# Weight limb splitting moved from quarter tiles to half tiles, with the first projection's splits placed explicitly in the modulation loop

A Trainium2 kernel in Tile, reviewed for correctness before it was run.

## The reference

~~~python
import jax, jax.numpy as jnp
from jax import lax
import numpy as np
D_MODEL = 2048
BATCH = 1
SEQ = 256
DEPTH = 1
GRID_W = 64
CTX_LEN = 256
EPS = 1e-6
MLA_HEADS = 8
MLA_NOPE = 128
MLA_ROPE = 64
MLA_V = 128
MLA_Q_RANK = 512
MLA_KV_RANK = 512
MLA_SCALE = (MLA_NOPE + MLA_ROPE) ** -0.5
ROPE_BASE = 10000.0
NA_HEADS = 4
NA_HEAD_DIM = 128
NA_KH = 8
NA_KW = 16
NA_SCALE = NA_HEAD_DIM ** -0.5
FN_GROUPS = 4
FN_CH = 128
MLA_WIDTH = MLA_HEADS * MLA_V
NA_WIDTH = NA_HEADS * NA_HEAD_DIM
FN_WIDTH = FN_GROUPS * FN_CH
MIX_WIDTH = MLA_WIDTH + NA_WIDTH + FN_WIDTH
IN_SPLITS = (MLA_Q_RANK, MLA_KV_RANK, MLA_ROPE, NA_WIDTH, NA_WIDTH, NA_WIDTH, FN_WIDTH)
IN_COLS = sum(IN_SPLITS)
D_FF = 5632
CONV_W = 3
Q_BLOCK = 128
kernel_name = 'hybrid_mla_natten_fnet_convffn_prefix'
def rmsnorm(x, g):
    xf = x.astype(jnp.float32)
    y = xf * lax.rsqrt(jnp.mean(xf * xf, axis=-1, keepdims=True) + EPS)
    return (y * g.astype(jnp.float32)).astype(x.dtype)
def split_columns(u):
    offs = np.cumsum(IN_SPLITS)[:-1].tolist()
    return jnp.split(u, offs, axis=-1)
def axial_angles(rows, cols):
    n = MLA_ROPE // 4
    freqs = ROPE_BASE ** (-jnp.arange(n, dtype=jnp.float32) / n)
    ang_r = rows.astype(jnp.float32)[:, None, None] * freqs
    ang_c = cols.astype(jnp.float32)[:, None, None] * freqs
    return ang_r, ang_c
def rotate(x, ang):
    n = x.shape[-1] // 2
    x1, x2 = x[..., :n], x[..., n:]
    cos, sin = jnp.cos(ang).astype(x.dtype), jnp.sin(ang).astype(x.dtype)
    return jnp.concatenate([x1 * cos - x2 * sin, x2 * cos + x1 * sin], axis=-1)
def axial_rope(x, ang_r, ang_c):
    h = x.shape[-1] // 2
    return jnp.concatenate([rotate(x[..., :h], ang_r), rotate(x[..., h:], ang_c)], axis=-1)
def mla_qkv(c_q, c_kv, k_r, g_q, w_uq, g_kv, w_ukv, angles):
    B, L, _ = c_q.shape
    q = (rmsnorm(c_q, g_q) @ w_uq).reshape(B, L, MLA_HEADS, MLA_NOPE + MLA_ROPE)
    kv = (rmsnorm(c_kv, g_kv) @ w_ukv).reshape(B, L, MLA_HEADS, MLA_NOPE + MLA_V)
    q_nope, q_rope = q[..., :MLA_NOPE], q[..., MLA_NOPE:]
    k_nope, v = kv[..., :MLA_NOPE], kv[..., MLA_NOPE:]
    k_rope = k_r[:, :, None, :]
    if angles is not None:
        q_rope = axial_rope(q_rope, *angles)
        k_rope = axial_rope(k_rope, *angles)
    q = jnp.concatenate([q_nope, q_rope], axis=-1)
    k = jnp.concatenate([k_nope, jnp.broadcast_to(k_rope, (B, L, MLA_HEADS, MLA_ROPE))], axis=-1)
    return q, k, v
def blocked_attention(q, k, v, scale):
    B, L, H, dq = q.shape
    dv = v.shape[-1]
    nb = L // Q_BLOCK
    qb = q.reshape(B, nb, Q_BLOCK, H, dq).transpose(1, 0, 2, 3, 4)
    def one_block(qi):
        s = jnp.einsum('bqhd,bkhd->bhqk', qi, k, preferred_element_type=jnp.float32) * scale
        p = jax.nn.softmax(s, axis=-1).astype(v.dtype)
        return jnp.einsum('bhqk,bkhd->bqhd', p, v)
    o = lax.map(one_block, qb)
    return o.transpose(1, 0, 2, 3, 4).reshape(B, L, H * dv)
def neighborhood_attention(q, k, v, k_ctx, v_ctx, rpb):
    B, S, H, d = q.shape
    rows = S // GRID_W
    kh = min(NA_KH, rows)
    qg = q.reshape(B, rows, GRID_W, H, d)
    kg = k.reshape(B, rows, GRID_W, H, d)
    vg = v.reshape(B, rows, GRID_W, H, d)
    w_idx = jnp.arange(GRID_W)
    col_start = jnp.clip(w_idx - NA_KW // 2, 0, GRID_W - NA_KW)
    col_idx = col_start[:, None] + jnp.arange(NA_KW)
    rel_col = col_idx - w_idx[:, None] + (NA_KW - 1)
    nwin = kh * NA_KW
    def one_row(r):
        rs = jnp.clip(r - kh // 2, 0, rows - kh)
        q_r = lax.dynamic_index_in_dim(qg, r, axis=1, keepdims=False)
        k_rows = lax.dynamic_slice_in_dim(kg, rs, kh, axis=1)
        v_rows = lax.dynamic_slice_in_dim(vg, rs, kh, axis=1)
        k_win = k_rows[:, :, col_idx]
        v_win = v_rows[:, :, col_idx]
        rel_row = rs + jnp.arange(kh) - r + (NA_KH - 1)
        bias = rpb[:, rel_row[None, :, None], rel_col[:, None, :]]
        s_win = jnp.einsum('bwhd,bawjhd->bhwaj', q_r, k_win, preferred_element_type=jnp.float32) * NA_SCALE
        s_win = s_win + bias.astype(jnp.float32)
        s_ctx = jnp.einsum('bwhd,bchd->bhwc', q_r, k_ctx, preferred_element_type=jnp.float32) * NA_SCALE
        s = jnp.concatenate([s_win.reshape(B, H, GRID_W, nwin), s_ctx], axis=-1)
        p = jax.nn.softmax(s, axis=-1).astype(v.dtype)
        p_win = p[..., :nwin].reshape(B, H, GRID_W, kh, NA_KW)
        p_ctx = p[..., nwin:]
        return (jnp.einsum('bhwaj,bawjhd->bwhd', p_win, v_win)
                + jnp.einsum('bhwc,bchd->bwhd', p_ctx, v_ctx))
    o = lax.map(one_row, jnp.arange(rows))
    return o.transpose(1, 0, 2, 3, 4).reshape(B, S, H * d)
def fourier_mix(f, w_fnet):
    B, L, _ = f.shape
    fg = f.reshape(B, L, FN_GROUPS, FN_CH).astype(jnp.float32)
    spec = jnp.fft.fft2(fg, axes=(1, 3), norm='ortho').real.astype(f.dtype)
    return jnp.einsum('blgc,gcd->blgd', spec, w_fnet).reshape(B, L, FN_WIDTH)
def conv_ffn(h, w_up, conv_w, conv_b, w_down):
    L = h.shape[1]
    u = h @ w_up
    up = jnp.pad(u, ((0, 0), (CONV_W // 2, CONV_W // 2), (0, 0)))
    u = sum(up[:, j:j + L] * conv_w[j] for j in range(CONV_W)) + conv_b
    gate, val = jnp.split(u, 2, axis=-1)
    return (jax.nn.silu(gate) * val) @ w_down
def heads(t, n_heads):
    B, L, _ = t.shape
    return t.reshape(B, L, n_heads, -1)
def setup_inputs(seed: int = 0) -> dict:
    key = jax.random.key(seed)
    ks = jax.random.split(key, 24)
    D = D_MODEL
    def nrm(k, shape, scale):
        return jax.random.normal(k, shape, jnp.float32) * scale
    return {
        'x': nrm(ks[0], (BATCH, SEQ, D), 1.0),
        'c': nrm(ks[1], (BATCH, D), 1.0),
        'ctx': nrm(ks[2], (BATCH, CTX_LEN, D), 1.0),
        'c_ctx': nrm(ks[3], (D,), 1.0),
        'w_mod': nrm(ks[4], (DEPTH, D, 6 * D), D ** -0.5),
        'b_mod': nrm(ks[5], (DEPTH, 6 * D), 0.02),
        'g_attn': 1.0 + nrm(ks[6], (DEPTH, D), 0.02),
        'g_ffn': 1.0 + nrm(ks[7], (DEPTH, D), 0.02),
        'w_in': nrm(ks[8], (DEPTH, D, IN_COLS), D ** -0.5),
        'g_q': 1.0 + nrm(ks[9], (DEPTH, MLA_Q_RANK), 0.02),
        'w_uq': nrm(ks[10], (DEPTH, MLA_Q_RANK, MLA_HEADS * (MLA_NOPE + MLA_ROPE)), MLA_Q_RANK ** -0.5),
        'g_kv': 1.0 + nrm(ks[11], (DEPTH, MLA_KV_RANK), 0.02),
        'w_ukv': nrm(ks[12], (DEPTH, MLA_KV_RANK, MLA_HEADS * (MLA_NOPE + MLA_V)), MLA_KV_RANK ** -0.5),
        'na_rpb': nrm(ks[13], (DEPTH, NA_HEADS, 2 * NA_KH - 1, 2 * NA_KW - 1), 0.1),
        'w_fnet': nrm(ks[14], (DEPTH, FN_GROUPS, FN_CH, FN_CH), FN_CH ** -0.5),
        'w_out': nrm(ks[15], (DEPTH, MIX_WIDTH, D), MIX_WIDTH ** -0.5),
        'w_up': nrm(ks[16], (DEPTH, D, 2 * D_FF), D ** -0.5),
        'conv_w': nrm(ks[17], (DEPTH, CONV_W, 2 * D_FF), CONV_W ** -0.5),
        'conv_b': nrm(ks[18], (DEPTH, 2 * D_FF), 0.02),
        'w_down': nrm(ks[19], (DEPTH, D_FF, D), D_FF ** -0.5),
        'g_final': 1.0 + nrm(ks[20], (D,), 0.02),
    }
def reference(x, c, ctx, c_ctx, w_mod, b_mod, g_attn, g_ffn, w_in, g_q, w_uq, g_kv, w_ukv,
              na_rpb, w_fnet, w_out, w_up, conv_w, conv_b, w_down, g_final):
    S = x.shape[1]
    pos = jnp.arange(S)
    angles = axial_angles(pos // GRID_W, pos % GRID_W)
    xc = ctx
    mod_in = jax.nn.silu(c)
    modc_in = jax.nn.silu(c_ctx)
    for l in range(DEPTH):
        ctx_out = l < DEPTH - 1
        sh1, sc1, gt1, sh2, sc2, gt2 = jnp.split((mod_in @ w_mod[l] + b_mod[l])[:, None, :], 6, axis=-1)
        csh1, csc1, cgt1, csh2, csc2, cgt2 = jnp.split(modc_in @ w_mod[l] + b_mod[l], 6, axis=-1)
        h = rmsnorm(x, g_attn[l]) * (1 + sc1) + sh1
        hc = rmsnorm(xc, g_attn[l]) * (1 + csc1) + csh1
        cq, ckv, kr, qn, kn, vn, f = split_columns(h @ w_in[l])
        cq_c, ckv_c, kr_c, qn_c, kn_c, vn_c, f_c = split_columns(hc @ w_in[l])
        q_m, k_m, v_m = mla_qkv(cq, ckv, kr, g_q[l], w_uq[l], g_kv[l], w_ukv[l], angles)
        q_mc, k_mc, v_mc = mla_qkv(cq_c, ckv_c, kr_c, g_q[l], w_uq[l], g_kv[l], w_ukv[l], None)
        o_mla = blocked_attention(q_m, jnp.concatenate([k_m, k_mc], axis=1),
                                  jnp.concatenate([v_m, v_mc], axis=1), MLA_SCALE)
        kn_c, vn_c = heads(kn_c, NA_HEADS), heads(vn_c, NA_HEADS)
        o_na = neighborhood_attention(heads(qn, NA_HEADS), heads(kn, NA_HEADS), heads(vn, NA_HEADS),
                                      kn_c, vn_c, na_rpb[l])
        o_fn = fourier_mix(f, w_fnet[l])
        x = x + gt1 * (jnp.concatenate([o_mla, o_na, o_fn], axis=-1) @ w_out[l])
        if ctx_out:
            o_mla_c = blocked_attention(q_mc, k_mc, v_mc, MLA_SCALE)
            o_na_c = blocked_attention(heads(qn_c, NA_HEADS), kn_c, vn_c, NA_SCALE)
            o_fn_c = fourier_mix(f_c, w_fnet[l])
            xc = xc + cgt1 * (jnp.concatenate([o_mla_c, o_na_c, o_fn_c], axis=-1) @ w_out[l])
        h2 = rmsnorm(x, g_ffn[l]) * (1 + sc2) + sh2
        x = x + gt2 * conv_ffn(h2, w_up[l], conv_w[l], conv_b[l], w_down[l])
        if ctx_out:
            h2c = rmsnorm(xc, g_ffn[l]) * (1 + csc2) + csh2
            xc = xc + cgt2 * conv_ffn(h2c, w_up[l], conv_w[l], conv_b[l], w_down[l])
    return rmsnorm(x, g_final)
_drawn_inputs = setup_inputs
def setup_inputs(seed=0):
    import zlib
    import numpy as np
    out = dict(_drawn_inputs(seed))
    spreads = {}
    factors = {'g_attn': 8.0,
     'g_ffn': 3.832,
     'g_q': 8.0,
     'g_kv': 8.0,
     'na_rpb': 8.0,
     'conv_b': 4.87,
     'g_final': 2.891}
    for name, (base, spread) in spreads.items():
        noise = np.random.default_rng([zlib.crc32(name.encode()), seed]).standard_normal(out[name].shape)
        drawn = base * np.exp(spread * noise) if base else spread * noise
        out[name] = __import__('jax').numpy.asarray(drawn.astype(out[name].dtype))
    for name, factor in factors.items():
        out[name] = (out[name] * factor).astype(out[name].dtype)
    return out
~~~

## The kernel before

This version passed the check below.

Parts that the change does not touch are left out, as marked.

~~~python
from contextlib import ExitStack
import concourse.bass as bass
import concourse.tile as tile
from concourse import mybir
from concourse._compat import with_exitstack
F32 = mybir.dt.float32
F32R = mybir.dt.float32r
AF = mybir.ActivationFunctionType
ALU = mybir.AluOpType
AX = mybir.AxisListType
PSUM = bass.MemoryType.PSUM
P = 128
D = 2048
KT = 16
SEQ = 256
CTX = 256
EPS = 1e-6
MLA_SCALE = 192 ** -0.5
NA_SCALE = 128 ** -0.5
NEG = -1.0e30
N_FF = 44
DMA_AHEAD = 2
M2_LAG = 3
SUM_LAG = 6
CQ_AT = (3, 4, 5)
N_A, G1_CUT = 7, 2
UP_FIRST = 2
UP_PLAIN = 8
H_AT = 2
LOOK_A = 2
LOOK_O = 4
RATES = dict(A=0.17, V=0.45, B=0.2, NA=0.16, F=0.135, FN=0.464, MLA=0.292, O=0.226, UP=0.132, DN=0.428)
SWAP16 = [(i + 16) % 32 for i in range(32)]
def _columns(*parts):
    at, o = {}, 0
    for n, w in parts:
        at[n] = (o, o + w)
        o += w
    return at, o
SM, SM_W = _columns(("ident", 128), ("c1", 16), ("gq", 4), ("gkv", 4), ("gffn", 16), ("bsh2", 16), ("bsc2", 16),
                    ("conv", 352))
SA, SA_W = _columns(("c2", 32), ("bm1", 64), ("ga", 32))
@with_exitstack
def block_kernel(ctx: ExitStack, tc: tile.TileContext, a, out):
    nc = tc.nc
    act, dve, pe, pool, sync = nc.scalar, nc.vector, nc.tensor, nc.gpsimd, nc.sync
    const = ctx.enter_context(tc.tile_pool(name="const", bufs=1))
    sp = ctx.enter_context(tc.tile_pool(name="sp", bufs=1))
    pp = ctx.enter_context(tc.tile_pool(name="pp", bufs=1, space=PSUM))
    cnt = [0]
    def nm(s):
        cnt[0] += 1
        return f"{s}_{cnt[0]}"
    def b8(shape, dt=F32, s="b8"):
        return sp.tile(shape, dt, tag="b8", bufs=12, name=nm(s))
    def h8(shape, dt=F32, s="h8"):
        return sp.tile(shape, dt, tag="h8", bufs=4, name=nm(s))
    def b2(shape=(P, 512), dt=F32, s="b2"):
        return sp.tile(list(shape), dt, tag="b2", bufs=5, name=nm(s))
    def b1(shape=(P, 256), dt=F32, s="b1"):
        return sp.tile(list(shape), dt, tag="b1", bufs=4, name=nm(s))
    def tiny(w, s="ty"):
        return sp.tile([P, w], F32, tag=f"ty{8 if w <= 8 else 32}", bufs=16 if w <= 8 else 3, name=nm(s))
    def bank(s="ps"):
        return pp.tile([P, 512], F32, tag="ps", bufs=8, name=nm(s))
    sm = const.tile([P, SM_W], F32, name="sm")
    sa = sp.tile([P, SA_W], F32, tag="wm2", bufs=4, name="sa")
    act.dma_start(sa, a["small_a"])
    def smv(n):
        return sm[:, SM[n][0] : SM[n][1]] if n in SM else sa[:, SA[n][0] : SA[n][1]]
    ident = smv("ident")
    rope = const.tile([P, 2, SEQ], F32, name="rope")
    ones_r = const.tile([P, P], F32R, name="ones_r")
    dve.memset(ones_r.bitcast(F32), 1.0)
    ones = ones_r.bitcast(F32)
    mhalf = const.tile([P, 8], F32, name="mhalf")
    dve.memset(mhalf, -0.5)
    idt = const.tile([P, P], F32, name="idt")
    pool.affine_select(idt, ones, [[1, P]], ALU.is_equal, 0.0, base=0, channel_multiplier=-1)
    cs = sp.tile([P, KT, 32], F32, tag="acc", bufs=3, name="cs")
    dve.memset(cs, 0.0)
    act.activation(cs[:, :, 0:2], smv("c2").rearrange("p (k j) -> p k j", j=2), AF.Silu)
    c1 = const.tile([P, KT], F32, name="c1")
    def rstd(dst, ssq, n):
        w = ssq.shape[-1]
        v = tiny(w, "v")
        dve.tensor_scalar(v, ssq, 1.0 / n, EPS, ALU.mult, ALU.add)
        pool.tensor_tensor(dst, v, mhalf[:, :w], ALU.pow)
    def mm3(ps, lH, lL, rH, rL, first, last, skip=False):
        pe.matmul(ps, lH, rH, start=first, stop=False, skip_group_check=skip)
        pe.matmul(ps, lH, rL, start=False, stop=False, skip_group_check=skip)
        ins = pe.matmul(ps, lL, rH, start=False, stop=last, skip_group_check=skip).ins
        paced(3 * rH.shape[-1])
        return ins
    def paced(n):
        pace[1] += pace[0] * n * 0.427e-3
        if pace[1] >= 1:
            pace[1] -= 1
            fill()
    def split(H, L, src, scale=None):
        if scale is None:
            act.copy(H, src)
            return dve.tensor_tensor(L, src, H.bitcast(F32), ALU.subtract).ins
        else:
            act.activation(H, src, AF.Identity, bias=0.0, scale=scale)
            return dve.scalar_tensor_tensor(L, src, scale, H.bitcast(F32), ALU.mult, ALU.subtract).ins
    order = []
    for g in range(KT):
        order += [("m", g, 0), ("m", g, 1)] + [("A", g // 2)] * (1 - g % 2)
    order += [("V", i) for i in range(4)] + [("B", i) for i in range(2)]
    for j in range(6):
        order += [("B", 2 + j)] * (j < 4) + [("B", 6 + i) for i in range(3) if CQ_AT[i] == j]
    order += [("B", 9)] + [("F", i) for i in range(4)]
    order += [("uq", 0), ("uk", 0), ("uv", 0), ("uq", 1), ("uk", 1), ("uq", 2), ("uk", 2), ("uq", 3), ("uk", 3), ("uv", 1)]
    order += [("o", i) for i in range(16)]
    chunks = [(0, 16), (16, 12), (28, 8), (36, 8)]
    for lo, n in chunks:
        order += [("u", 2 * j + s) for j in range(lo, lo + n) for s in range(2)]
        order += [("d", (lo // 4 + q) * 4 + nb) for nb in range(4) for q in range(n // 4)]
    src = {"m": ("wm1", 2048), "A": ("wA", 1792), "V": ("wV", 2048), "B": ("wB", 2048), "F": ("wF", 2048),
           "uq": ("uq", 1536), "uk": ("uk", 1024), "uv": ("uv", 2048), "o": ("wo", 2048), "u": ("wup", 2048),
           "d": ("wdn", 2048)}
    raws, hls, late_half = {}, {}, []
    recent, last_split, last_dma = [None], [None], [None]
    pace = [0.0, 0.0]
    look = [4]
    ahead = [DMA_AHEAD]
    first_up = [("u", n) for n in range(2 * UP_FIRST)]
    quarters = []
    for key in order:
        if key == first_up[0]:
            quarters += [(k, i) for i in range(4) for k in first_up]
        elif key[0] != "m" and key not in first_up:
            quarters += [(key, i) for i in range(4)]
    lo, n = chunks[-1]
    kept = [("d", (lo // 4 + q) * 4 + 3) for q in range(n // 4 - 1)]
    st = [0, 0]
    def quarter(key):
        if key in kept:
            return b8([P, 2, 512], F32R, s="hk")
        return sp.tile([P, 2, 512], F32R, tag="hl", bufs=6, name=nm("hl"))
    def emit_dma(upto):
        while st[0] <= min(upto, len(order) - 1):
            key = order[st[0]]
            name, w = src[key[0]]
            idx = key[1] * 2 + key[2] if key[0] == "m" else key[1]
            raw = b8([P, 2048], s="raw")
            if key[0] == "A":
                sync.dma_start(raw[:, : w // 2], a[name][idx, :, : w // 2])
                late_half.append((raw[:, w // 2 : w], a[name][idx, :, w // 2 :]))
            else:
                last_dma[0] = sync.dma_start(raw[:, :w], a[name][idx]).ins
                if late_half and key[0] == "m" and key[2] == 1:
                    sync.dma_start(*late_half.pop())
            raws[key] = raw
            st[0] += 1
    def raw_tile(key, ahead):
        emit_dma(order.index(key) + ahead)
        return raws.pop(key)
    def take(key, i):
        n = quarters.index((key, i))
        while st[1] <= min(n + look[0], len(quarters) - 1):
            k, q = quarters[st[1]]
            if st[1] > n and order[order.index(k) - 1][0] == "m" and q == 0:
                break
            emit_dma(order.index(k) + ahead[0])
            o, hs = (896 * (q // 2) + 512 * (q % 2), 512 - 128 * (q % 2)) if k[0] == "A" else (
                q * src[k[0]][1] // 4, src[k[0]][1] // 4)
            t = quarter(k)
            with ExitStack() as held:
                if k == ("A", 0):
                    for made in x_made if q < 2 else (hx_made[-1], hmade[-1]):
                        held.enter_context(tc.issue_after(made))
                ins = split(t[:, 0, :hs], t[:, 1, :hs], raws[k][:, o : o + hs])
            hls[k, q] = recent[0] = t
            last_split[0] = ins
            if q == 3:
                raws.pop(k)
            st[1] += 1
        return hls.pop((key, i))
    def take4(key):
        return [take(key, i) for i in range(4)]
    b2v = const.tile([P, 2, KT], F32, name="b2v")
    gates = {}
    KIND = ("g", "sh", "sc", "g")
    M2 = [(blk, kt) for blk in (0, 1, 4, 5, 2, 3, 6, 7) for kt in range(KT)]
    m2 = {"dma": 0, "acc": 0, "t": {}, "due": None, "age": 0}
    def m2_dma(n):
        if m2["dma"] >= len(M2):
            return
        with ExitStack() as held:
            if m2["dma"] < 4 or m2["dma"] >= 96:
                hold = pool.tensor_copy(tiny(1, "hold"), recent[0][:, 1, 0:1].bitcast(F32)).ins
                held.enter_context(tc.issue_after(hold))
            for i in range(m2["dma"], min(m2["dma"] + n, len(M2))):
                blk, kt = M2[i]
                w = sp.tile([P, 1024], F32, tag="wm2", bufs=4, name=nm("wm2"))
                pool.dma_start(w, a["wm2"][blk * 16 + kt])
                m2["t"][i] = w
        m2["dma"] = min(m2["dma"] + n, len(M2))
    def m2_acc(flush=False):
        with tc.issue_after(last_split[0]):
            while m2["acc"] < m2["dma"] - (0 if flush else M2_LAG):
                i = m2["acc"]
                blk, kt = M2[i]
                w = m2["t"].pop(i)
                if kt == 0:
                    m2["a"] = sp.tile([P, 1024], F32, tag="acc", bufs=3, name=nm("acc"))
                    dve.tensor_scalar(m2["a"], w, c1[:, 0:1], None, ALU.mult)
                else:
                    dve.scalar_tensor_tensor(m2["a"], w, c1[:, kt : kt + 1], m2["a"], ALU.mult, ALU.add)
                m2["acc"] += 1
                if kt == KT - 1:
                    m2_end(blk, m2["a"])
    def m2_end(blk, acc):
# ... lines 216 to 218 left out
        H, L = [sp.tile([P, 1024], F32R, tag="acc", bufs=3, name=nm("acl")) for _ in range(2)]
        split(H, L, acc)
        m2["due"], m2["age"] = (blk, (H, L)), 0
    def m2_sum(now=False):
# ... lines 223 to 226 left out
        if KIND[blk // 2] != "g":
            ps = bank()
            for j in range(8):
                pe.matmul(ps[:, 2 * j : 2 * j + 2], v[:, j * P : (j + 1) * P], ones[:, 0:2], start=True, stop=True)
            o = "sh sc".split().index(KIND[blk // 2])
            dve.tensor_copy(b2v[:, o, 8 * (blk % 2) : 8 * (blk % 2) + 8],
                            ps[:, 0:16].rearrange("p (j o) -> p j o", o=2)[:, :, 0])
            return
        if blk % 2 == 0:
            gates[blk // 6] = b8([P, D], s="gate")
            sync.dma_start(gates[blk // 6], a["bgate"][blk // 6 : blk // 6 + 1, :].broadcast_to((P, D)))
        for h in range(2):
# ... lines 239 to 244 left out
    def fill():
        m2_sum()
        m2_acc(m2["dma"] == len(M2))
        m2_dma(1)
    def fill_to(n):
        while m2["acc"] < n:
            fill()
        m2_sum(True)
    xT = [b8([P, 4, 512], s="xT") for _ in range(4)]
    ssrx = const.tile([P, 16], F32, name="ssrx")
    ssx, sst, rx = ssrx[:, 0:8], ssrx[:, 8:12], ssrx[:, 12:16]
    xt = []
    for t in range(4):
        x_ = h8([P, D], s="x")
        for h in range(2):
            sync.dma_start(x_[:, h * 1024 : (h + 1) * 1024],
                           (a["x"] if t < 2 else a["ctx"])[(t % 2) * P : (t % 2 + 1) * P, h * 1024 : (h + 1) * 1024])
        xt.append(x_)
    emit_dma(order.index(("m", 1, 1)))
    hmade, hx_made, g1_last, m_mm, x_made = [], [], [], [], []
    def x_in():
        for t in range(4):
            for h in range(2):
                junk = sp.tile([P, 1024], F32, tag="acc", bufs=3, name=nm("junk"))
                last = act.activation(junk, xt[t][:, h * 1024 : (h + 1) * 1024], AF.Square,
                                      accum_out=ssx[:, 2 * t + h : 2 * t + h + 1]).ins
                for m in (2 * h, 2 * h + 1):
                    ps = bank()
                    for k in range(4):
                        kt = 4 * m + k
                        pe.transpose(ps[:, k * P : (k + 1) * P], xt[t][:, kt * P : (kt + 1) * P], idt)
                    copied = dve.tensor_copy(xT[m][:, :, t * P : (t + 1) * P], ps.rearrange("p (k q) -> p k q", k=4)).ins
        x_made.extend([last, copied])
        with tc.issue_after(last):
            act.dma_start(sm, a["small"])
    rxb = b2(s="rxb")
    def x_rms():
        sv = ssx.rearrange("p (t h) -> p t h", h=2)
        with tc.issue_after(x_made[1]):
            dve.tensor_tensor(sst, sv[:, :, 0], sv[:, :, 1], ALU.add)
        rstd(rx, sst, D)
        dgs = b2(s="dgx")
        r = dve.tensor_tensor(dgs.rearrange("p (t q) -> p t q", t=4),
                              idt.rearrange("p (o q) -> p o q", o=1).broadcast_to((P, 4, P)),
                              rx.rearrange("p (t o) -> p t o", o=1).broadcast_to((P, 4, P)), ALU.mult)
        x_made[1] = r.ins
        ps = bank()
        with tc.issue_after(m_mm[0]):
            x_made.append(pe.matmul(ps, ones, dgs, start=True, stop=True).ins)
        x_made[0] = act.copy(rxb, ps).ins
    hx, hc = [None] * 4, [None] * 4
    wt = {}
    bm1 = smv("bm1").rearrange("p (g s j) -> p g s j", g=KT, s=2)
    ga = smv("ga").rearrange("p (g j) -> p g j", g=KT)
    ms = bank("ms")
    def mod1_mm(g):
        with ExitStack() as held:
            if g:
                held.enter_context(tc.issue_after(g1_last[-1]))
            for q in range(2):
                w = raw_tile(("m", g, q), 6)
                w = w.rearrange("p (k n) -> p k n", k=8)
                for k in range(8):
                    r = 32 * (k % 4)
                    ins = pe.matmul(ms[r : r + 32, 0:256], cs[:, 8 * q + k, :], w[:, k, :], start=(q == 0 and k < 4),
                                    stop=(q == 1 and k >= 4), tile_position=(0, r)).ins
                m_mm.append(ins)
        sb = b1(s="part")
        act.copy(sb, ms[:, 0:256])
        return sb
    def mod1_h(kt, sb):
        with ExitStack() as held:
            for made in g1_last[-1:] if kt else x_made[1:]:
                held.enter_context(tc.issue_after(made))
            for s in range(2):
                pe.transpose(ms[:, 256 + s * P : 256 + (s + 1) * P], sb[:, s * P : (s + 1) * P], idt)
            t = tiny(4, "mt")
            tv = t.rearrange("p (s j) -> p s j", s=2)
            quarters_ = ms[:, 256:512].rearrange("p (s r c) -> p s c r", s=2, r=4)[:, :, 0:2, :]
            dve.tensor_reduce(tv, quarters_, AX.X, ALU.add)
        dve.tensor_tensor(tv, tv, bm1[:, kt], ALU.add)
        dve.scalar_tensor_tensor(tv[:, 1], tv[:, 1], 1.0, ga[:, kt], ALU.add, ALU.mult)
        m = kt // 4
        xk = xT[m][:, kt % 4, :]
        with ExitStack() as held:
            if kt:
                held.enter_context(tc.issue_after(hmade[-1]))
            dve.tensor_tensor(xk, xk, rxb, ALU.mult)
        if hx[m] is None:
            hx[m] = h8([P, 2, 4, SEQ], F32R, s="hx")
            hc[m] = b8([P, 2, 4, SEQ], F32R, s="hc")
        for j, hh in enumerate((hx, hc)):
            xs = xT[m][:, kt % 4, j * SEQ : (j + 1) * SEQ]
            A, B = tv[:, 1, j : j + 1], tv[:, 0, j : j + 1]
            H, L = hh[m][:, 0, kt % 4, :], hh[m][:, 1, kt % 4, :]
            h32 = b1(s="h32")
            hmade.append(dve.tensor_scalar(h32, xs, A, B, ALU.mult, ALU.add).ins)
            hx_made.append(act.activation(H, xs, AF.Identity, bias=B, scale=A).ins)
            dve.tensor_tensor(L, h32, H.bitcast(F32), ALU.subtract)
    def hsl(hh, kt, lo=0, n=SEQ):
        t = hh[kt // 4]
        return t[:, 0, kt % 4, lo : lo + n], t[:, 1, kt % 4, lo : lo + n]
    def g1(kt, tiles):
        for i in tiles:
            if i in (0, 4):
                wt["A"] = take(("A", kt // 2), 2 * (kt % 2) + i // 4)
            w, c0 = wt["A"], (i % 4) * P
            lH, lL = w[:, 0, c0 : c0 + P], w[:, 1, c0 : c0 + P]
            mm3(accs[i][:, :SEQ], lH, lL, *hsl(hx, kt), first=(kt == 0), last=(kt == KT - 1), skip=True)
            g1_last.append(mm3(accs[i][:, SEQ:], lH, lL, *hsl(hc, kt), first=False, last=(kt == KT - 1), skip=True))
    x_in()
    sb0 = mod1_mm(0)
    x_rms()
    accs = [bank(f"g1_{i}") for i in range(N_A)]
    for g in range(KT):
        if g == 0:
            mod1_h(0, sb0)
            continue
        if g == 1:
            g1(0, range(0, 4))
            with tc.issue_after(hx_made[-1]):
                act.dma_start(rope, a["rope"])
                act.activation(c1, smv("c1"), AF.Silu)
            pace[0] = RATES["A"]
        sb = mod1_mm(g)
        n = 5 if g == 1 else G1_CUT
        g1(g - 1, range(4 if g == 1 else 0, n))
        mod1_h(g, sb)
        g1(g - 1, range(n, N_A))
    g1(KT - 1, range(N_A))
    knH, knL = b8([P, 4, 512], F32R, s="knH"), b8([P, 4, 512], F32R, s="knL")
    ckv = b8([P, 4, 512], s="ckv")
    def ckv_evac(i, ps):
        act.copy(ckv[:, i, :], ps)
    for i in range(4):
        split(knH[:, i, :], knL[:, i, :], accs[i])
    for i in range(3):
        ckv_evac(i, accs[4 + i])
    def proj_T(key, ps, both, part=None):
        for kt in range(*((0, KT), (0, KT // 2), (KT // 2, KT))[0 if part is None else part + 1]):
            k = kt % 4
            if k == 0:
                t = take(key, kt // 4)
            lH, lL = t[:, 0, k * P : (k + 1) * P], t[:, 1, k * P : (k + 1) * P]
            mm3(ps[:, :SEQ], lH, lL, *hsl(hx, kt), first=(kt == 0), last=(kt == KT - 1), skip=True)
            if both:
                mm3(ps[:, SEQ:], lH, lL, *hsl(hc, kt), first=False, last=(kt == KT - 1), skip=True)
    def proj_N(kind, toks):
        pss = [bank() for _ in toks]
        for q in range(4):
            for k in range(4):
                kt = 4 * q + k
                t = take((kind, q), k)
                rH, rL = t[:, 0, :], t[:, 1, :]
                for ps, (hh, tt) in zip(pss, toks):
                    lH, lL = hsl(hh, kt, tt * P, P)
                    mm3(ps, lH, lL, rH, rL, kt == 0, kt == KT - 1)
        return pss
    pace[0] = RATES["V"]
    vnH, vnL = b8([P, 4, 512], F32R, s="vnH"), b8([P, 4, 512], F32R, s="vnL")
    for i, ps in enumerate(proj_N("V", [(hx, 0), (hx, 1), (hc, 0), (hc, 1)])):
        split(vnH[:, i, :], vnL[:, i, :], ps)
    pace[0] = RATES["B"]
    ps = bank()
    proj_T(("B", 0), ps, True)
    ckv_evac(3, ps)
    krH = const.tile([P, 512], F32R, name="krH")
    krL = const.tile([P, 512], F32R, name="krL")
# ... lines 413 to 420 left out
    def qr_limbs(q):
        def limbs(src):
            for i, hs in enumerate(halves):
                act.copy(q[hs, i, 2, :], src[hs])
            for i, hs in enumerate(halves):
                dve.tensor_tensor(q[halves[1 - i], i, 2, :], src[hs], q[hs, i, 2, :].bitcast(F32), ALU.subtract)
        return limbs
    ps = bank()
    proj_T(("B", 1), ps, True)
    rope_T(ps[:, :SEQ], lambda r: split(krH[:, :SEQ], krL[:, :SEQ], r))
    split(krH[:, SEQ:], krL[:, SEQ:], ps[:, SEQ:])
    def kv_rms():
        ssk = b2(s="ssk")
# ... lines 434 to 448 left out
    def kv_norm(dgs):
        ps = bank()
        pe.matmul(ps, ones, dgs, start=True, stop=True)
        kvH, kvL = b8([P, 4, 512], F32R, s="kvH"), b8([P, 4, 512], F32R, s="kvL")
        gkv = smv("gkv")
        for i in range(4):
            dve.scalar_tensor_tensor(ckv[:, i, :], ckv[:, i, :], gkv[:, i : i + 1], ps, ALU.mult, ALU.mult)
            split(kvH[:, i, :], kvL[:, i, :], ckv[:, i, :])
        return kvH, kvL
    mix = [None] * 4
    def mixt(m):
        if mix[m] is None:
            mix[m] = b8([P, 2, 4, SEQ], F32R, s="mix")
        return mix[m]
    def softmax(S, e, scale_ap=None):
        mx, total, inv = tiny(1, "mx"), tiny(1, "sm"), tiny(1, "rs")
        dve.tensor_reduce(mx, S, AX.X, ALU.max)
        if scale_ap is None:
            dve.tensor_scalar(mx, mx, -1.0, None, ALU.mult)
        else:
            dve.tensor_scalar(mx, mx, scale_ap, -1.0, ALU.mult, ALU.mult)
        act.activation(e, S, AF.Exp, bias=mx, scale=1.0 if scale_ap is None else scale_ap, accum_out=total)
        dve.reciprocal(inv, total)
        act.activation(e, e, AF.Copy, bias=0.0, scale=inv)
        return e
    def pt_stage(e, PT, qt):
# ... lines 475 to 477 left out
        pv = ps.rearrange("p (k q) -> p k q", k=4)
        split(PT[:, 0, :, qt * P : (qt + 1) * P], PT[:, 1, :, qt * P : (qt + 1) * P], pv)
    def pv_stage(PT, vH, vL, head, m, j):
        ps = bank()
        for k in range(4):
            mm3(ps[:, :SEQ], vH[:, k, head * P : (head + 1) * P], vL[:, k, head * P : (head + 1) * P], PT[:, 0, k, :],
                PT[:, 1, k, :], k == 0, k == 3)
        split(mixt(m)[:, 0, j, :], mixt(m)[:, 1, j, :], ps[:, :SEQ])
    cq = b8([P, 2, 4, SEQ], F32R, s="cq")
    ssq = const.tile([P, SEQ], F32, name="ssq")
    gq = smv("gq")
    def cq_unit(i, part):
# ... lines 490 to 495 left out
        if i == 0:
            act.activation(ssq, ps[:, :SEQ], AF.Square)
        else:
            sq = b1(s="sqq")
            act.activation(sq, ps[:, :SEQ], AF.Square)
            dve.tensor_tensor(ssq, ssq, sq, ALU.add)
        split(cq[:, 0, i, :], cq[:, 1, i, :], ps[:, :SEQ], gq[:, i : i + 1])
    def na_scores(h):
        es = []
        T = b2((P, 2, SEQ), s="T")
        for qt, r in [(qt, r) for qt in range(2) for r in range(2)]:
            lo = (3 - (2 * qt + r)) * 64
            with tc.issue_after(last_dma[0]):
                sync.dma_start(T[r * 64 : (r + 1) * 64, qt, :], a["T"][:, h, lo : lo + 256])
        for qt in range(2):
# ... lines 511 to 521 left out
    for j in range(6):
# ... lines 523 to 533 left out
        if 1 <= j < 5:
            PT = PTs[j - 1] = b8([P, 2, 4, SEQ], F32R, s="PT")
# ... lines 536 to 548 left out
    def fn_m():
        w = fn["w"]
        M = fn["M"] = h8([P, 2, 2, 512], F32R, s="M")
# ... lines 552 to 556 left out
    def fn_dft(g):
# ... lines 558 to 562 left out
        AB = fn[g] = b8([P, 2, 512], F32R, s="AB")
        split(AB[:, 0, :], AB[:, 1, :], ps)
    def fn_out(g):
        M, AB = fn["M"], fn[g]
# ... lines 567 to 577 left out
    rq = const.tile([P, 2], F32, name="rq")
# ... lines 579 to 610 left out
    def k_proj(p, i):
        if i == 0:
            wt["k"] = take4(("uk", p))
            kh[p] = h8([P, 2, 2, 512], F32R, s="kh")
        hl = wt["k"]
        ps = bank()
        for k in range(4):
            w, c0 = hl[k], i * 128
            mm3(ps, w[:, 0, c0 : c0 + 128], w[:, 1, c0 : c0 + 128], kvH[:, k, :], kvL[:, k, :], k == 0, k == 3)
        split(kh[p][:, 0, i, :], kh[p][:, 1, i, :], ps)
    def mla_scores(h):
        p, i = h // 2, h % 2
        q, kk = qh[p], kh[p]
        es = []
        for qt in range(2):
            ps = bank()
            qs = slice(qt * P, (qt + 1) * P)
            mm3(ps, q[:, 0, i, qs], q[:, 1, i, qs], kk[:, 0, i, :], kk[:, 1, i, :], True, False)
            pe.matmul(ps, q[:, i, 2, qs], krH, start=False, stop=False)
            pe.matmul(ps, q[:, i, 2, qs], krL, start=False, stop=True)
            es.append(softmax(ps, b2(s="e"), rq[:, qt : qt + 1]))
        return es
    wo_ps = {}
    def wo_unit(nb, q, ks=range(4), t_outer=False):
# ... lines 635 to 637 left out
        ws = {}
        for k, t in [(k, t) for t in range(2) for k in ks] if t_outer else [(k, t) for k in ks for t in range(2)]:
            if k not in ws:
                ws[k] = take(("o", nb * 4 + q), k)
            mm3(wo_ps[nb][t], m[:, 0, k, t * P : (t + 1) * P], m[:, 1, k, t * P : (t + 1) * P], ws[k][:, 0, :], ws[k][:, 1, :],
                q == 0 and k == 0, q == 3 and k == 3)
    pace[0] = RATES["FN"]
    look[0] = LOOK_A
    fn_m()
    q_proj(0)
# ... lines 648 to 672 left out
    for h in range(8):
        for d in dense[h][0]:
            d()
        nxt = mla_scores(h + 1) if h < 7 else None
        PT = b8([P, 2, 4, SEQ], F32R, s="PT")
        for qt in range(2):
# ... lines 679 to 683 left out
    pace[0] = RATES["O"]
    look[0] = LOOK_O
    x2 = [b8([P, D], s="x2") for _ in range(2)]
    for t in range(2):
        sync.dma_start(x2[t], a["x"][t * P : (t + 1) * P, :])
    ss2 = const.tile([P, 2, 4], F32, name="ss2")
    A2 = const.tile([P, KT], F32, name="A2")
    B2 = const.tile([P, KT], F32, name="B2")
    h2 = [h8([P, 2, 4, SEQ + 8], F32R, s="h2") for _ in range(4)]
    def x2_cols(nb, t, gate, ss=None):
        cols = slice(nb * 512, nb * 512 + 512)
        tm = sp.tile([P, 512], F32, tag="acc", bufs=3, name=nm("tm"))
# ... lines 696 to 699 left out
    def h_cols(nb):
        for i in range(2):
# ... lines 702 to 706 left out
            for k in range(2):
                kt = 4 * nb + 2 * i + k
                h = h2[nb]
                split(h[:, 0, kt % 4, :SEQ], h[:, 1, kt % 4, :SEQ], ps[:, k * SEQ : (k + 1) * SEQ], A2[:, kt : kt + 1])
    for nb in range(4):
        for q in range(4):
            if nb or q == 3:
                wo_unit(nb, q, t_outer=(nb == 3 and q == 3))
        if nb == 0:
            fill_to(32)
        for t in range(2):
            x2_cols(nb, t, gates[0], ss2)
        if nb == H_AT:
            fill_to(64)
            dve.tensor_tensor(A2, b2v[:, 1, :], smv("bsc2"), ALU.add)
            dve.scalar_tensor_tensor(A2, A2, 1.0, smv("gffn"), ALU.add, ALU.mult)
        for n in range(nb + 1) if nb == H_AT else [nb] if nb > H_AT else []:
            h_cols(n)
    fill_to(96)
    dve.tensor_tensor(B2, b2v[:, 0, :], smv("bsh2"), ALU.add)
    for m in range(4):
        for j in range(2):
            b = B2[:, 4 * m : 4 * m + 4].rearrange("p (k o) -> p k o", o=1)
            split(h2[m][:, 0, :, SEQ + j : SEQ + j + 1], h2[m][:, 1, :, SEQ + j : SEQ + j + 1], b)
    s2, r2 = tiny(2, "s2"), tiny(2, "r2")
    dve.tensor_reduce(s2, ss2, AX.X, ALU.add)
    rstd(r2, s2, D)
    rb = sp.tile([P, SEQ], F32, tag="rb", bufs=1, name="rb")
    def rb_make():
        ps = bank()
        for t in range(2):
            dg = b1((P, P), s="dg")
            dve.tensor_scalar(dg, ident, r2[:, t : t + 1], None, ALU.mult)
            pe.matmul(ps[:, t * P : (t + 1) * P], ones, dg, start=True, stop=True)
        dve.tensor_copy(rb, ps[:, :SEQ])
    conv = smv("conv").rearrange("p (j f) -> p j f", f=4)
    ss3 = const.tile([P, 2, 4], F32, name="ss3")
    def up_mm(n):
        pss = [bank() for _ in n]
        for q in range(4):
            for i, ps in zip(n, pss):
                w = take(("u", i), q)
                for k in range(4):
                    kt = 4 * q + k
                    mm3(ps[:, : SEQ + 2], w[:, 0, k * P : (k + 1) * P], w[:, 1, k * P : (k + 1) * P],
                        *hsl(h2, kt, 0, SEQ + 2), kt == 0, kt == KT - 1)
            if q == 0 and len(n) > 2:
                rb_make()
        return pss
    hn = []
    def hn_make(m):
        t = sp.tile([P, 4, SEQ], F32, tag="acc", bufs=3, name=nm("hf"))
        dve.tensor_tensor(t, h2[m][:, 0, :, :SEQ].bitcast(F32), h2[m][:, 1, :, :SEQ].bitcast(F32), ALU.add)
        dve.tensor_tensor(t, t, rb.rearrange("p (o n) -> p o n", o=1).broadcast_to((P, 4, SEQ)), ALU.mult)
        hn.append(b8([P, 4, 2, SEQ], F32R, s="hn"))
        for k in range(4):
            b = B2[:, 4 * m + k : 4 * m + k + 1]
            H, L = hn[m][:, k, 0, :], hn[m][:, k, 1, :]
            act.activation(H, t[:, k, :], AF.Identity, bias=b, scale=1.0)
            dve.scalar_tensor_tensor(L, t[:, k, :], b, H.bitcast(F32), ALU.add, ALU.subtract)
    def up_mm2(i):
        ps = bank()
        for q in range(4):
            w = take(("u", i), q)
            for k in range(4):
                kt = 4 * q + k
                h = hn[q]
                pe.matmul(ps, w[:, 0, k * P : (k + 1) * P], h[:, k].rearrange("p s n -> p (s n)"), start=kt == 0, stop=False, skip_group_check=True)
                pe.matmul(ps[:, :SEQ], w[:, 1, k * P : (k + 1) * P], h[:, k, 0, :], start=False, stop=kt == KT - 1,
                          skip_group_check=True)
                paced(3 * SEQ)
        return ps
    def up_act(j, pss, plain):
        cv = []
        for s in range(2):
            ps = pss[s]
            c = conv[:, 2 * j + s, :]
            if plain:
# ... lines 785 to 787 left out
                act.activation(ps[:, :SEQ], ps[:, :SEQ], AF.Identity, bias=ub, scale=1.0)
            else:
                lo = b1(s="lo")
                act.copy(lo, ps[:, SEQ:])
                dve.tensor_tensor(ps[:, :SEQ], ps[:, :SEQ], lo, ALU.add)
            t = b2((P, SEQ), s="cv")
            act.activation(t, ps[:, :SEQ], AF.Identity, bias=c[:, 3:4], scale=c[:, 1:2])
            dve.scalar_tensor_tensor(t[:, 1:], ps[:, : SEQ - 1], c[:, 0:1], t[:, 1:], ALU.mult, ALU.add)
            dve.scalar_tensor_tensor(t[:, : SEQ - 1], ps[:, 1:SEQ], c[:, 2:3], t[:, : SEQ - 1], ALU.mult, ALU.add)
            cv.append(t)
        act.activation(cv[0], cv[0], AF.Silu)
        dve.tensor_tensor(cv[0], cv[0], cv[1], ALU.mult)
# ... lines 800 to 813 left out
    for ci, (lo, n) in enumerate(chunks):
        last = ci == len(chunks) - 1
        at = []
        pend = []
        def store():
            i, v = pend.pop(0)
            if i % 4 == 0:
                at.append((b8 if ci == 0 and i < UP_PLAIN else h8)([P, 2, 4, SEQ], F32R, s="act"))
            split(at[i // 4][:, 0, i % 4, :], at[i // 4][:, 1, i % 4, :], v)
        j = lo
        while j < lo + n:
            g = UP_FIRST if j == 0 else 1
            pss = []
            plain = j < UP_PLAIN
            if ci == 0:
                pace[0] = RATES["UP"] * (0.5 if plain else 1)
            if g > 1:
                pss = up_mm(range(2 * j, 2 * j + 2 * g))
            elif plain:
                pss = up_mm([2 * j]) + up_mm([2 * j + 1])
            else:
                pss = [up_mm2(2 * j), up_mm2(2 * j + 1)]
            for i in range(g):
                v = up_act(j + i, pss[2 * i : 2 * i + 2], plain)
                if plain and (j + i) % 2:
                    hn_make((j + i) // 2)
                if pend:
                    store()
                pend.append((j + i - lo, v))
            j += g
        store()
# ... lines 845 to 847 left out
        if last:
            gfin = b8([P, D], s="gfin")
            sync.dma_start(gfin, a["gfin"][0:1, :].broadcast_to((P, D)))
        for nb in range(4):
            if ci == 0 and nb == 2:
                fill_to(128)
                pace[0] = 0
            wo_ps[nb] = [bank() for _ in range(2)]
            ws = {}
            qk = [(q, k) for q in range(n // 4) for k in range(4)]
            for q, k, t in ([(q, k, t) for t in range(2) for q, k in qk] if last and nb == 3 else
                            [(q, k, t) for q, k in qk for t in range(2)]):
                if (q, k) not in ws:
                    ws[q, k] = take(("d", (lo // 4 + q) * 4 + nb), k)
                w = ws[q, k]
                mm3(wo_ps[nb][t], at[q][:, 0, k, t * P : (t + 1) * P], at[q][:, 1, k, t * P : (t + 1) * P],
                    w[:, 0, :], w[:, 1, :], q == 0 and k == 0, q == n // 4 - 1 and k == 3)
            for t in range(2):
                x2_cols(nb, t, gates[1], ss3 if last else None)
                if last and nb < 3:
                    cols = slice(nb * 512, nb * 512 + 512)
                    dve.tensor_tensor(x2[t][:, cols], x2[t][:, cols], gfin[:, cols], ALU.mult)
                elif last:
                    finish(t)
def _layout(i):
# ... lines 873 to 877 left out
    def tiles_k(w, k):
        K, N = w.shape
        return cont(w.reshape(K // (k * P), k, P, N).transpose(0, 2, 1, 3)).reshape(K // (k * P), P, k * N)
    def tiles_n(w):
        K, N = w.shape
# ... lines 883 to 885 left out
    wm = i["w_mod"][0]
    sh = wm[:, :2048].reshape(2, 8, P, KT, 1, P)
    sc = wm[:, 2048:4096].reshape(2, 8, P, KT, 1, P)
    d["wm1"] = cont(cat([sh, sc], axis=4).transpose(3, 0, 2, 1, 4, 5)).reshape(32, P, 2048)
    d["wm2"] = cont(wm[:, 4096:].reshape(KT, P, 8, 1024).transpose(2, 0, 1, 3)).reshape(128, P, 1024)
# ... lines 891 to 933 left out
    CS = np.concatenate([np.cos(t256), np.sin(t256)], axis=1).reshape(2, P, 512).transpose(1, 0, 2).reshape(P, 1024)
    k = 1.0 / np.sqrt(256.0 * 128.0)
    CS = np.concatenate([CS, np.cos(t128) * k, -np.sin(t128) * k], axis=1).astype(f32)
# ... lines 937 to 948 left out
def kernel(**inputs):
# ... lines 950 to 956 left out
    for name, v in laid.items():
        v = np.ascontiguousarray(v)
        arrays[f"in_{name}_dram"] = v
        aps[name] = nc.dram_tensor(f"in_{name}_dram", v.shape, F32, kind="ExternalInput").ap()
    out = nc.dram_tensor("out_0_dram", (SEQ, D), F32, kind="ExternalOutput").ap()
# ... lines 962 to 966 left out
~~~

## The change

The change splits each raw weight tile into its high and low F32R limbs in two halves rather than four quarters, so ACT and DVE run fewer and larger instructions in the same SBUF space (three 8 KiB slots instead of six 4 KiB slots). `take` still hands out quarter views, and its look-ahead is now counted on half tiles. In the first projection the splits leave the look-ahead path. `a_limbs` issues the ACT copy of the next half right after the modulation row is evacuated, and the returned `low` issues the DVE subtraction behind that trip's `h32` work, so neither engine delays the modulation chain.

~~~diff
--- before.py
+++ after.py
@@ -27,9 +27,9 @@
 UP_FIRST = 2
 UP_PLAIN = 8
 H_AT = 2
 LOOK_A = 2
-LOOK_O = 4
+LOOK_O = 3
 RATES = dict(A=0.17, V=0.45, B=0.2, NA=0.16, F=0.135, FN=0.464, MLA=0.292, O=0.226, UP=0.132, DN=0.428)
 SWAP16 = [(i + 16) % 32 for i in range(32)]
 def _columns(*parts):
     at, o = {}, 0
@@ -122,24 +122,24 @@
            "d": ("wdn", 2048)}
     raws, hls, late_half = {}, {}, []
     recent, last_split, last_dma = [None], [None], [None]
     pace = [0.0, 0.0]
-    look = [4]
+    look = [0]
     ahead = [DMA_AHEAD]
     first_up = [("u", n) for n in range(2 * UP_FIRST)]
-    quarters = []
+    half_tiles = []
     for key in order:
         if key == first_up[0]:
-            quarters += [(k, i) for i in range(4) for k in first_up]
+            half_tiles += [(k, i) for i in range(2) for k in first_up]
         elif key[0] != "m" and key not in first_up:
-            quarters += [(key, i) for i in range(4)]
+            half_tiles += [(key, i) for i in range(2)]
     lo, n = chunks[-1]
     kept = [("d", (lo // 4 + q) * 4 + 3) for q in range(n // 4 - 1)]
     st = [0, 0]
-    def quarter(key):
+    def limb_tile(key):
         if key in kept:
-            return b8([P, 2, 512], F32R, s="hk")
-        return sp.tile([P, 2, 512], F32R, tag="hl", bufs=6, name=nm("hl"))
+            return b8([P, 2, 1024], F32R, s="hk")
+        return sp.tile([P, 2, 1024], F32R, tag="hl", bufs=3, name=nm("hl"))
     def emit_dma(upto):
         while st[0] <= min(upto, len(order) - 1):
             key = order[st[0]]
             name, w = src[key[0]]
@@ -156,29 +156,31 @@
             st[0] += 1
     def raw_tile(key, ahead):
         emit_dma(order.index(key) + ahead)
         return raws.pop(key)
+    def raw_half(k, h):
+        w = src[k[0]][1] // 2
+        return raws[k][:, h * w : (h + 1) * w]
     def take(key, i):
-        n = quarters.index((key, i))
-        while st[1] <= min(n + look[0], len(quarters) - 1):
-            k, q = quarters[st[1]]
-            if st[1] > n and order[order.index(k) - 1][0] == "m" and q == 0:
-                break
+        n = 2 * half_tiles.index((key, i // 2)) + i % 2
+        while 2 * st[1] <= n + look[0] and st[1] < len(half_tiles):
+            k, h = half_tiles[st[1]]
             emit_dma(order.index(k) + ahead[0])
-            o, hs = (896 * (q // 2) + 512 * (q % 2), 512 - 128 * (q % 2)) if k[0] == "A" else (
-                q * src[k[0]][1] // 4, src[k[0]][1] // 4)
-            t = quarter(k)
+            v = raw_half(k, h)
+            t = limb_tile(k)
+            w = v.shape[-1]
             with ExitStack() as held:
                 if k == ("A", 0):
-                    for made in x_made if q < 2 else (hx_made[-1], hmade[-1]):
+                    for made in x_made if h < 1 else (hx_made[-1], hmade[-1]):
                         held.enter_context(tc.issue_after(made))
-                ins = split(t[:, 0, :hs], t[:, 1, :hs], raws[k][:, o : o + hs])
-            hls[k, q] = recent[0] = t
-            last_split[0] = ins
-            if q == 3:
+                last_split[0] = split(t[:, 0, :w], t[:, 1, :w], v)
+            hls[k, h] = recent[0] = t
+            if h == 1:
                 raws.pop(k)
             st[1] += 1
-        return hls.pop((key, i))
+        t = hls[key, i // 2] if i % 2 == 0 else hls.pop((key, i // 2))
+        w = src[key[0]][1] // 4 if key[0] != "A" else 512
+        return t[:, :, (i % 2) * w : src[key[0]][1] // 2 if i % 2 else w]
     def take4(key):
         return [take(key, i) for i in range(4)]
     b2v = const.tile([P, 2, KT], F32, name="b2v")
     gates = {}
@@ -260,9 +262,9 @@
             sync.dma_start(x_[:, h * 1024 : (h + 1) * 1024],
                            (a["x"] if t < 2 else a["ctx"])[(t % 2) * P : (t % 2 + 1) * P, h * 1024 : (h + 1) * 1024])
         xt.append(x_)
     emit_dma(order.index(("m", 1, 1)))
-    hmade, hx_made, g1_last, m_mm, x_made = [], [], [], [], []
+    hmade, hx_made, g1_last, m_mm, x_made, parts = [], [], [], [], [], []
     def x_in():
         for t in range(4):
             for h in range(2):
                 junk = sp.tile([P, 1024], F32, tag="acc", bufs=3, name=nm("junk"))
@@ -309,9 +311,9 @@
                     ins = pe.matmul(ms[r : r + 32, 0:256], cs[:, 8 * q + k, :], w[:, k, :], start=(q == 0 and k < 4),
                                     stop=(q == 1 and k >= 4), tile_position=(0, r)).ins
                 m_mm.append(ins)
         sb = b1(s="part")
-        act.copy(sb, ms[:, 0:256])
+        parts.append(act.copy(sb, ms[:, 0:256]).ins)
         return sb
     def mod1_h(kt, sb):
         with ExitStack() as held:
             for made in g1_last[-1:] if kt else x_made[1:]:
@@ -351,8 +353,23 @@
             w, c0 = wt["A"], (i % 4) * P
             lH, lL = w[:, 0, c0 : c0 + P], w[:, 1, c0 : c0 + P]
             mm3(accs[i][:, :SEQ], lH, lL, *hsl(hx, kt), first=(kt == 0), last=(kt == KT - 1), skip=True)
             g1_last.append(mm3(accs[i][:, SEQ:], lH, lL, *hsl(hc, kt), first=False, last=(kt == KT - 1), skip=True))
+    def a_limbs(kt, made):
+        k, h = ("A", kt // 2), kt % 2
+        emit_dma(order.index(k))
+        v, t = raw_half(k, h), limb_tile(k)
+        assert half_tiles[st[1]] == (k, h)
+        with tc.issue_after(made):
+            act.copy(t[:, 0, :896], v)
+        def low():
+            with tc.issue_after(hmade[-1]):
+                last_split[0] = dve.tensor_tensor(t[:, 1, :896], v, t[:, 0, :896].bitcast(F32), ALU.subtract).ins
+        hls[k, h] = recent[0] = t
+        if h == 1:
+            raws.pop(k)
+        st[1] += 1
+        return low
     x_in()
     sb0 = mod1_mm(0)
     x_rms()
     accs = [bank(f"g1_{i}") for i in range(N_A)]
@@ -366,12 +383,15 @@
                 act.dma_start(rope, a["rope"])
                 act.activation(c1, smv("c1"), AF.Silu)
             pace[0] = RATES["A"]
         sb = mod1_mm(g)
+        low = a_limbs(g, parts[-1])
         n = 5 if g == 1 else G1_CUT
         g1(g - 1, range(4 if g == 1 else 0, n))
         mod1_h(g, sb)
+        low()
         g1(g - 1, range(n, N_A))
+    look[0] = LOOK_O
     g1(KT - 1, range(N_A))
     knH, knL = b8([P, 4, 512], F32R, s="knH"), b8([P, 4, 512], F32R, s="knL")
     ckv = b8([P, 4, 512], s="ckv")
     def ckv_evac(i, ps):
@@ -742,16 +762,17 @@
     conv = smv("conv").rearrange("p (j f) -> p j f", f=4)
     ss3 = const.tile([P, 2, 4], F32, name="ss3")
     def up_mm(n):
         pss = [bank() for _ in n]
-        for q in range(4):
+        for half in range(2):
             for i, ps in zip(n, pss):
-                w = take(("u", i), q)
-                for k in range(4):
-                    kt = 4 * q + k
-                    mm3(ps[:, : SEQ + 2], w[:, 0, k * P : (k + 1) * P], w[:, 1, k * P : (k + 1) * P],
-                        *hsl(h2, kt, 0, SEQ + 2), kt == 0, kt == KT - 1)
-            if q == 0 and len(n) > 2:
+                for q in (2 * half, 2 * half + 1):
+                    w = take(("u", i), q)
+                    for k in range(4):
+                        kt = 4 * q + k
+                        mm3(ps[:, : SEQ + 2], w[:, 0, k * P : (k + 1) * P], w[:, 1, k * P : (k + 1) * P],
+                            *hsl(h2, kt, 0, SEQ + 2), kt == 0, kt == KT - 1)
+            if half == 0 and len(n) > 2:
                 rb_make()
         return pss
     hn = []
     def hn_make(m):
~~~

## The check

The check is the build for the chip, then a run in the instruction-level simulator with its race detector on. The run must end, and the outputs must be finite and agree with the reference within bounds. The ways it can end:

A. it passes
B. a data race: two accesses to the same memory (SBUF, PSUM or DRAM) that nothing orders, a PSUM bank conflict among them
C. a semaphore race: a wait that different increments can meet, or an increment or clear that is not ordered with a wait and can change what the wait sees
D. deadlock or hang: instructions wait on each other for ever, whether the build finds the cycle, the simulator stops, or the run times out
E. NaN or inf turns up in an output or on the way
F. wrong values: finite, but they differ from the reference by more than the check allows
G. a read of memory that was never written or still holds another tile's data, or an access out of bounds
H. the build refuses the kernel: no space, an operand or instruction that the hardware rules do not allow, or a check of the builder such as low-precision accumulation
I. the chip stops the program with an error

## The review, before the run

No semaphore is written by hand. Tile derives ordering from the traced accesses, so the questions are slots, indices and whether each read follows its write in code order.

**Checked and found safe**
- Space: `hl` was 6 × 4 KiB and is now 3 × 8 KiB. A kept `("d", 39)` half is [P, 2, 1024], exactly one `b8` slot, and takes two slots where four were used.
- Views: for A, `raw_half` gives 896 columns and `take` returns 0:512 and 512:896, matching tiles 0–3 and 4–6. For other keys, `src // 4` gives equal quarters.
- Order: `half_tiles[g]` is `("A", g // 2), g % 2`. The first `take` makes half 0, so the assert in `a_limbs` holds for g = 1..15.
- Late DMA half: `("m", g, 1)` is emitted before `a_limbs(g)`, so the second half of an A raw tile is queued before it is read.
- Slots in the A loop: half g reuses the slot of half g−3, whose matmuls are in trip g−2.
- Look-ahead of 3: an odd quarter reaches idx+2, which is three halves. In `wo_unit(..., t_outer=True)` four halves are wanted, but the extra split only waits for matmuls that do not need it. The old version overcommitted its six slots in the same way (4 held + 4).
- `take4` with `LOOK_A` = 2 holds two halves plus one ahead, which fits.
- `up_mm`: the half-major loop matches the order of the `first_up` halves. `rb_make` moves later but still precedes `hn_make`.
- Numerics: the same copy and subtraction on the same elements.

**The doubtful place: `recent[0]`**

`a_limbs` runs `hls[k, h] = recent[0] = t` when only `act.copy(t[:, 0, :896], v)` has been traced. The write of `t[:, 1, :896]` is inside `low()`, called after `g1(g - 1, range(..., n))` and `mod1_h`. `recent[0]` has another reader. `m2_dma` emits `pool.tensor_copy(tiny(1, "hold"), recent[0][:, 1, 0:1].bitcast(F32))` while `m2["dma"] < 4`, and it is reached from `mm3` → `paced` → `fill`. A fill inside that window reads the low limb before any write to it has been traced.

The pace decides whether this happens. Each `mm3` adds 0.17 × 768 × 0.427e-3 = 0.05575, so fills fall on counted `mm3` calls 18, 36, 54 and 72. Those are exactly the four fills with a hold.

Counting starts in trip 1, after `g1(0, range(0, 4))`. Trip 1 adds 2 + 4 = 6. Every later trip adds 4 calls between `a_limbs` and `low`, then 10 after `low`.
- Trip 2: window 7–10, rest 11–20. Fill 18 comes after `low`, so it is safe.
- Trip 3: window 21–24, rest 25–34. No fill.
- Trip 4: window 35–38. **Fill 36 falls inside**, on the second `mm3` of `g1(3, range(0, 2))`.
- Trip 5: window 49–52; fill 54 is after it. Trip 6: window 63–66; fill 72 is after it.

At fill 36 `m2["dma"]` is 1, so the hold is emitted. `recent[0]` is half 4, whose low limb has not been written. Half 4 sits in half 1's slot, so those bytes still belong to half 1. Tile finds no producer for the Pool read, and it orders the later DVE subtraction behind the read as an overwrite. The simulator refuses such a read. That the copied value is never used does not help.

The old code set `recent[0]` only after the full `split`, so this read was always covered. Later holds (`m2["dma"] >= 96`) follow `take`, which still sets it after `split`.

The least trusted line is `hls[k, h] = recent[0] = t` in `a_limbs`.

Chances: A 7%, B 4%, C 1%, D 5%, E 2%, F 1%, G 77%, H 2%, I 1%.

Forecast: G.

## The result

The version read memory that it had not written, or went out of bounds.

~~~text
RuntimeError: Attempt to read data for sbuf tensor hl_88_562 (id: 78) accessed memory that's potentially conflicting with
  - hl_64_333 (line 141, id: 54)
~~~

## The repair

A later version passed the same check. Against the failing version:

~~~diff
--- before.py
+++ after.py
@@ -358,19 +358,20 @@
         k, h = ("A", kt // 2), kt % 2
         emit_dma(order.index(k))
         v, t = raw_half(k, h), limb_tile(k)
         assert half_tiles[st[1]] == (k, h)
         with tc.issue_after(made):
             act.copy(t[:, 0, :896], v)
         def low():
             with tc.issue_after(hmade[-1]):
                 last_split[0] = dve.tensor_tensor(t[:, 1, :896], v, t[:, 0, :896].bitcast(F32), ALU.subtract).ins
-        hls[k, h] = recent[0] = t
+            recent[0] = t
+        hls[k, h] = t
         if h == 1:
             raws.pop(k)
         st[1] += 1
         return low
     x_in()
     sb0 = mod1_mm(0)
     x_rms()
     accs = [bank(f"g1_{i}") for i in range(N_A)]
     for g in range(KT):
~~~

## Why

`a_limbs` publishes a half-written tile. It traces `act.copy(t[:, 0, :896], v)`, which writes the high limb, and then runs `hls[k, h] = recent[0] = t`. The low limb `t[:, 1, :896]` is written only when `low()` is called, after the first `g1` of the trip and `mod1_h`.

The tile has a second reader, through `recent[0]`. `m2_dma` emits `pool.tensor_copy(tiny(1, "hold"), recent[0][:, 1, 0:1].bitcast(F32))` while `m2["dma"] < 4`, which is the low limb's first column. It is reached from inside the matmul loop through `mm3`, `paced` and `fill`.

**When it happens.** Each `mm3` adds 0.17 × 768 × 0.427e-3 = 0.05575 to the pace, so the first four fills fall on counted calls 18, 36, 54 and 72. After `pace[0] = RATES["A"]`, trip 1 makes 6 calls. Every later trip makes 4 between `a_limbs` and `low`, then 10 after `low`. Trip 2 is 7–20, trip 3 is 21–34, and trip 4 opens with 35–38. Call 36 lies in that window. Calls 18, 54 and 72 lie after `low` in trips 2, 5 and 6.

**The tile names agree.** The first number in a name is the running count of `nm`. Counting the calls in code order:
- Up to the start of the `g` loop there are 53.
- `mod1_h(0, sb0)` makes 5, giving 58.
- The `take` for the first A half is 59.
- `mod1_mm(1)` makes three raw tiles and one part, giving 63.
- `a_limbs(1)` therefore makes `hl_64`, half 1.

From there to `a_limbs(4)` there are 24 more:
- the rest of trip 1: 3;
- trip 2: 9, including the hold and weight tile of fill 18;
- trip 3: 8;
- trip 4, up to its limb tile: 4.

That is `hl_88`, half 4. With `bufs=3`, half 4 takes the slot of half 1.

At fill 36 `recent[0]` is thus `hl_88`. Its high limb has been written in code order, and the hold reads the low limb, whose bytes still belong to `hl_64`. This is the pair in the message. The DVE subtraction is traced later, so it cannot serve as the producer of that read.

**The repair.** `recent[0] = t` moves into `low()`, after the subtraction, and `hls[k, h] = t` stays outside. At fill 36 `recent[0]` is now half 3, whose two limbs were both traced in trip 3. The hold has a real producer again, as in the passing version, where `recent[0]` was set after the whole `split`. This is a cure: no unwritten byte is read any more, and the hold again waits for a finished split.

The change of `hls` to its own line has no effect of its own: the assignment stays where it was, and `g1` takes that half only after `low()`, in the next trip or, for the last half, after the loop. The half tiles, the three slots, the new look-ahead, `LOOK_O = 3` and the loop order in `up_mm` are all kept by the version that passed, so none of them fails by itself.

**Not settled.** The message names the two tiles but not the reading instruction. That it is the hold rests on the code, the name count and the repair. That the other three early fills are harmless in the failing version follows from the count and is not shown by the message.

## On a chip

By the code the outputs would not change: the stale column goes into a one-column `hold` tile that nothing reads, and the matmuls read the low limb only after the subtraction. What would be lost is the hold's tie to the newest split, so the `wm2` load could be issued earlier than meant. Nothing shown says that a chip rejects such a read.

## The review in hindsight

The review named the fault, the line and the trip, and the result bears it out. The deciding step was to ask who reads the tile through `recent[0]`, besides the consumer of `hls`, and then to work out the pace: "**Fill 36 falls inside**, on the second `mm3` of `g1(3, range(0, 2))`." Without that count the window would have been only a suspicion, since three of the four early fills miss it. The statement that half 4 sits in half 1's slot is confirmed by the names `hl_88` and `hl_64`, which the `nm` calls give when counted out.

One sentence is loose: "Those are exactly the four fills with a hold" is true only of the early ones, as the review says itself further down, where it clears the holds at `m2["dma"] >= 96`.

## What to carry to other kernels

When one step that fills a buffer is divided into two that are issued apart, list every name through which the buffer becomes visible, and check that each read through it comes, in code order, after the writes of the bytes it touches; where one does not, move the publication behind them. Include readers that only use the buffer for ordering and throw the value away, since the simulator checks their bytes like any other. If a paced helper can fire between the two steps, compute at which calls it fires: here one early fill in four hit the window.
